# A change to a kernel

A Trainium2 kernel in raw Bass. Each change is traced through the code before it is run; then its result is given, and at the end why.

## The inputs

From the reference program:

~~~python
D_MODEL = 1024
BATCH = 1
SEQ = 512
DEPTH = 1
N_META = 16
GRID_W = 64
MLA_HEADS = 8
MLA_NOPE = 64
MLA_ROPE = 32
MLA_V = 64
MLA_QK = MLA_NOPE + MLA_ROPE
Q_LORA = 384
KV_LORA = 256
NA_HEADS = 8
NA_HEAD_DIM = 64
NA_MAX_ROWS = 8
NA_KW = 16
D_FF = 2816
Q_BLOCK = 128
ROPE_THETA = 10000.0
EPS = 1e-6
MLA_WIDTH = MLA_HEADS * MLA_V
NA_WIDTH = NA_HEADS * NA_HEAD_DIM
IN_SPLITS = (Q_LORA, KV_LORA, MLA_ROPE, NA_WIDTH, NA_WIDTH, NA_WIDTH, D_MODEL, D_MODEL)
IN_WIDTH = Q_LORA + KV_LORA + MLA_ROPE + 3 * NA_WIDTH + 2 * D_MODEL
kernel_name = 'hybrid_mla_natten_macaron_block'
_drawn_inputs = setup_inputs
def setup_inputs(seed: int = 0) -> dict:
    key = jax.random.key(seed)
    ks = jax.random.split(key, 24)
    def dense(k, shape, fan_in):
        return jax.random.normal(k, shape, jnp.float32) * fan_in ** -0.5
    def gain(k, shape):
        return 1.0 + 0.02 * jax.random.normal(k, shape, jnp.float32)
    L = DEPTH
    return {
        'x': jax.random.normal(ks[0], (BATCH, SEQ, D_MODEL), jnp.float32),
        'meta_tokens': jax.random.normal(ks[1], (N_META, D_MODEL), jnp.float32),
        'ffn1_norm': gain(ks[2], (L, D_MODEL)),
        'ffn1_w_gate': dense(ks[3], (L, D_MODEL, D_FF), D_MODEL),
        'ffn1_w_up': dense(ks[4], (L, D_MODEL, D_FF), D_MODEL),
        'ffn1_w_down': dense(ks[5], (L, D_FF, D_MODEL), D_FF),
        'mix_norm': gain(ks[6], (L, D_MODEL)),
        'w_in': dense(ks[7], (L, D_MODEL, IN_WIDTH), D_MODEL),
        'mla_q_a_norm': gain(ks[8], (L, Q_LORA)),
        'mla_w_uq': dense(ks[9], (L, Q_LORA, MLA_HEADS * MLA_QK), Q_LORA),
        'mla_kv_a_norm': gain(ks[10], (L, KV_LORA)),
        'mla_w_ukv': dense(ks[11], (L, KV_LORA, MLA_HEADS * (MLA_NOPE + MLA_V)), KV_LORA),
        'mla_q_head_norm': gain(ks[12], (L, MLA_QK)),
        'mla_k_head_norm': gain(ks[13], (L, MLA_QK)),
        'na_q_head_norm': gain(ks[14], (L, NA_HEAD_DIM)),
        'na_k_head_norm': gain(ks[15], (L, NA_HEAD_DIM)),
        'na_rel_bias': 0.02 * jax.random.normal(ks[16], (L, NA_HEADS, 2 * NA_MAX_ROWS - 1, 2 * NA_KW - 1), jnp.float32),
        'w_branch_a': dense(ks[17], (L, MLA_WIDTH, D_MODEL), MLA_WIDTH),
        'w_branch_b': dense(ks[18], (L, NA_WIDTH, D_MODEL), NA_WIDTH),
        'w_out': dense(ks[19], (L, D_MODEL, D_MODEL), D_MODEL),
        'ffn2_norm': gain(ks[20], (L, D_MODEL)),
        'ffn2_w_gate': dense(ks[21], (L, D_MODEL, D_FF), D_MODEL),
        'ffn2_w_up': dense(ks[22], (L, D_MODEL, D_FF), D_MODEL),
        'ffn2_w_down': dense(ks[23], (L, D_FF, D_MODEL), D_FF),
    }
def setup_inputs(seed=0):
    import zlib
    import numpy as np
    out = dict(_drawn_inputs(seed))
    spreads = {}
    factors = {'ffn1_norm': 6.468,
     'mix_norm': 8.0,
     'mla_q_a_norm': 8.0,
     'mla_kv_a_norm': 8.0,
     'mla_q_head_norm': 8.0,
     'mla_k_head_norm': 8.0,
     'na_q_head_norm': 8.0,
     'na_k_head_norm': 8.0,
     'na_rel_bias': 60.853,
     'ffn2_norm': 20.24}
    for name, (base, spread) in spreads.items():
        noise = np.random.default_rng([zlib.crc32(name.encode()), seed]).standard_normal(out[name].shape)
        drawn = base * np.exp(spread * noise) if base else spread * noise
        out[name] = __import__('jax').numpy.asarray(drawn.astype(out[name].dtype))
    for name, factor in factors.items():
        out[name] = (out[name] * factor).astype(out[name].dtype)
    return out
~~~

## The kernel

This version passes the check below. Parts that the changes do not touch are left out, as marked.

~~~python
from contextlib import ExitStack
import numpy as np
import concourse.bass as bass
from concourse import mybir
F32 = mybir.dt.float32
F32R = mybir.dt.float32r
BF16 = mybir.dt.bfloat16
ALU = mybir.AluOpType
ACT = mybir.ActivationFunctionType
AX = mybir.AxisListType
P = 128
D = 1024
DK = D // P
SEQ = 512
META = 16
T = SEQ + META
HALF = T // 2
FF = 2816
FC = FF // P
EPS = 1e-6
CONSTS = 5
PIECE = 1024
SLOTS = 3
HEADS = 8
PAIRS = HEADS // 2
QK = 96
NOPE = 64
ROPE = 32
HD = 64
QL = 384 // P
KL = 256 // P
ROWS = 8
BLK = 16
NEG = -1e30
G_FFN1, G_MIX, G_FFN2, G_QA, G_KVA, G_NAQ, G_NAK, G_MQ, G_MK = 0, 8, 16, 24, 27, 29, 30, 31, 32
# ... lines 36 to 54 stand in the diff
T_PAIR, FILL_PAIR = 2, 3
# ... lines 56 to 75 stand in the diff
        if isinstance(i, int):
            return start + sum(n in names for step in self.jobs[:i] for n in step) + at
        per = sum(n in names for n in self.jobs[1])
        return start + sum(n in names for n in self.jobs[0]) - per + at + per * i
    def job(self, name, i):
        return self._count(self.j, i, {n for w in self.jobs for n in w}, name) + 1
# ... lines 82 to 92 stand in the diff
    return isinstance(i, int) and i == 0
def block_at(x):
    return (0, META) if x == 0 else (META + P * (x - 1), P)
class Own:
    def __init__(self, eng, semaphore):
        self.eng, self.semaphore = eng, semaphore
        self.base = self.n = self.per = self.i = 0
    def after(self, instruction):
        instruction.then_inc(self.semaphore, 1)
        self.n += 1
        self.eng.wait_ge(self.semaphore, self.base + self.n + (self.per * self.i if self.per else 0))
    def enter(self, per, i):
        self.base, self.n, self.per, self.i = self.base + self.n, 0, per, i
# ... lines 106 to 112 stand in the diff
        def sb(name, shape, dt=F32):
            return ctx.enter_context(nc.sbuf_tensor(name, shape, dt))
        def sem(name):
            return ctx.enter_context(nc.semaphore(name))
        TILE = 4 * T
# ... lines 118 to 121 left out
        def at(name, byte, shape, dt=F32):
            return nc.alloc_sbuf_tensor_at(name, shape, dt, offset=byte)
# ... lines 124 to 145 left out
        pm_lo = at("pm_lo", hid_at + TILE, [META, T], F32R)
        scratch = take(6 * TILE)
        silu = at("silu", scratch, [P, T])
        hid = at("hid", scratch + TILE, [P, T])
# ... lines 150 to 160 stand in the diff
        late = take(2 * TILE + 2 * MASK_W + 8 * (MASK_W + 3 * META))
        cos = at("cos", late, [P, T])
        sin = at("sin", late + TILE, [P, T])
        na_mask = at("na_mask", late + 2 * TILE, [P, MASK_W], BF16)
        na_bias = at("na_bias", late + 2 * TILE + 2 * MASK_W, [P, 2, MASK_W + 3 * META])
# ... lines 166 to 174 left out
        p_lo = at("p_lo", pt_at + 4 * TILE, [P, 4, T], F32R)
        v_hi = at("v_hi", take(20 * P), [P, 5, P], F32R)
        v_lo = at("v_lo", take(20 * P), [P, 5, P], F32R)
        o_at = take(8 * TILE)
# ... lines 179 to 184 stand in the diff
        m_k = at("m_k", next_at + 2 * TILE, [P, 2, T])
        na_v = at("na_v", next_at, [P, T])
        na_q = at("na_q", next_at + TILE, [P, T])
# ... lines 188 to 193 stand in the diff
        lat = at("lat", pt_at, [P, QL + KL, T])
        lat_sq = at("lat_sq", o_at, [P, QL + KL, T])
        o_hi = at("o_hi", mix, [P, 8, T], F32R)
        o_lo = at("o_lo", mix + 8 * TILE, [P, 8, T], F32R)
        g_hi = at("g_hi", mix + 16 * TILE, [P, DK, T], F32R)
        g_lo = at("g_lo", mix + 24 * TILE, [P, DK, T], F32R)
        ps = ctx.enter_context(nc.psum_tensor("ps", [P, 8, 512], F32))
        load_x = [sem(f"load_x{m}") for m in range(DK)]
        load_c = sem("load_c")
        loaded = [sem(f"w_loaded{s}") for s in range(SLOTS)]
        hi_done = sem("w_hi_done")
        lo_done = sem("w_lo_done")
        jobs = sem("pe_jobs")
        free = [sem(f"psum_free{p}") for p in range(4)]
# ... lines 208 to 232 left out
        o_hi_done = sem("o_hi_done")
        o_split = sem("o_split")
# ... lines 235 to 240 stand in the diff
        def pair(p):
            return ps[:, 2 * p:2 * p + 2, 0:HALF]
        def two(ap):
            return ap.rearrange("p (a c) -> p a c", a=2)
        dve = Own(nc.vector, dve_own)
        def wait(eng, semaphore, value):
            if not isinstance(value, int) or value > 0:
                eng.wait_ge(semaphore, value)
        def split_hi(c, i, left):
            s = c % SLOTS
            nc.scalar.wait_ge(loaded[s], 16 * (c // SLOTS + 1 + i))
            wait(nc.scalar, jobs, left)
            nc.scalar.activation(w_hi[:, s, :], w_raw[:, s, :], ACT.Copy).then_inc(hi_done, 1)
        def split_lo(c, i):
            s = c % SLOTS
            nc.vector.wait_ge(hi_done, c + 1 + 3 * i)
            nc.vector.tensor_tensor(w_lo[:, s, :], w_raw[:, s, :], w_hi[:, s, :],
                                    ALU.subtract).then_inc(lo_done, 1)
        def weight(c, k, width=P):
            s = c % SLOTS
            return w_hi[:, s, k * width:(k + 1) * width], w_lo[:, s, k * width:(k + 1) * width]
        def three_passes(dst, w, r, first, last, rows=P):
            for n, (x, y) in enumerate(((w[0], r[0]), (w[0], r[1]), (w[1], r[0]))):
                for a in range(2):
                    mm = nc.tensor.matmul(dst[0:rows, a, :], x, y[:, a * HALF:(a + 1) * HALF],
                                          start=first and n == 0, stop=last and n == 2)
            return mm
        def x_tile(k):
            return x_hi[:, k, :], x_lo[:, k, :]
# ... lines 270 to 345 left out
            def gate(i):
                nc.scalar.wait_ge(jobs, up_job(j, 0, i))
                if not (isinstance(i, int) and i == 0):
                    nc.scalar.wait_ge(free[1], up_prior(b, 1, i - 1) + 1)
                nc.scalar.activation(two(silu[:]), pair(0), ACT.Silu).then_inc(free[0], 1)
# ... lines 351 to 419 left out
        def act_latents(j, b):
            for k in range(6):
# ... lines 422 to 427 left out
                else:
                    nc.scalar.activation(two(lat[:, k - 1, :]), pair(p), ACT.Copy)
                    nc.scalar.activation(two(lat_sq[:, k - 1, :]), pair(p), ACT.Square).then_inc(free[p], 1)
# ... lines 431 to 436 left out
        def dve_latents(j, b):
            for k in range(6):
                split_lo(C_LAT + 3 + k, 0)
            for k, (p, g, tiles) in enumerate(((2, G_QA, range(QL)), (3, G_KVA, range(QL, QL + KL)))):
# ... lines 441 to 443 left out
                for t in tiles:
                    col = g + t - tiles[0]
                    nc.vector.scalar_tensor_tensor(lat[:, t, :], lat[:, t, :], gain[:, col:col + 1], rstd[:],
# ... lines 447 to 453 stand in the diff
            return mm
        def pe_na_part(name, lo, hi, at, c, i):
            p, _, prior = at
            if lo == 0:
                nc.tensor.wait_ge(free[p], prior)
                if name in PARTS:
                    nc.tensor.wait_ge(lo_done, c + 1 + 3 * i)
                elif name == "vt":
                    nc.tensor.sem_inc(small_turn, 1)
            if name == "vt":
                for x in range(5):
                    q0, rows = block_at(x)
                    mm = nc.tensor.transpose(ps[0:rows, 2 * p + (x == 0), P * max(x - 1, 0):P * max(x, 1)],
                                             na_v[:, q0:q0 + rows], mat[:, 0, :])
                mm.then_inc(jobs, 1)
                return
            if name == "st":
                for x in range(5):
                    q0, n = block_at(x)
                    nc.tensor.matmul(ps[0:n, 2 * p, STAT + 2 * x:STAT + 2 * x + 2], sq[:, 1, q0:q0 + n],
                                     mat[:, 1, 0:P:HD], start=True, stop=True)
                for a in range(2):
                    mm = nc.tensor.matmul(pair(p)[:, a, :], mat[:, 1, :], sq[:, 0, a * HALF:(a + 1) * HALF],
# ... lines 477 to 483 left out
        def act_na_part(name, at, c, i, n, buffers_read):
            p, job, _ = at
            nc.scalar.wait_ge(jobs, job)
            if name == "vt":
                nc.scalar.activation(val[:, 1:5, ds(P * n, P)], ps[:, 2 * p, :].rearrange("p (x f) -> p x f", f=P),
                                     ACT.Copy)
                nc.scalar.activation(val[0:META, 0, ds(P * n, P)], ps[0:META, 2 * p + 1, 0:P],
                                     ACT.Copy).then_inc(free[p], 1)
                return
            if name == "v":
                nc.scalar.activation(two(na_v[:]), pair(p), ACT.Copy).then_inc(free[p], 1)
            elif name == "st":
                nc.scalar.activation(q_rms[:, 1:5, :],
                                     ps[:, 2 * p, STAT + 2:STAT + 10].rearrange("p (x e) -> p x e", e=2),
                                     ACT.Sqrt, bias=eps[:, 1:2])
                nc.scalar.activation(q_rms[0:META, 0, :], ps[0:META, 2 * p, STAT:STAT + 2],
                                     ACT.Sqrt, bias=eps[0:META, 1:2])
                nc.scalar.wait_ge(rms_read, 2 + 2 * n)
                nc.scalar.activation(two(rms[:]), pair(p), ACT.Sqrt, bias=eps[:, 0:1],
                                     scale=1.0 / HD).then_inc(free[p], 1)
                return
            else:
                if name == "q" and buffers_read is not None:
                    nc.scalar.wait_ge(*buffers_read)
                dst, g, k = (na_q, G_NAQ, 1) if name == "q" else (na_k, G_NAK, 0)
# ... lines 509 to 518 stand in the diff
            if second:
                nc.vector.wait_ge(rms_read, count)
        def dve_na_key(at, n, second):
# ... lines 522 to 524 left out
            if second:
                nc.vector.tensor_tensor(na_k[:], na_k[:], rstd[:], ALU.mult).then_inc(na_k_ready, 1)
                nc.vector.wait_ge(na_k_ready, n + 1)
        def dve_m_key(at, n, e, second):
            if not second:
                nc.vector.wait_ge(free[at[0]], at[2] + 1)
            half_reciprocal(slice(0, QK), second, 2 + 2 * PAIRS + 2 * (2 * n + e + 1))
            if second:
# ... lines 533 to 538 stand in the diff
            nc.tensor.wait_ge(free[p], prior)
            if name == "V0":
                nc.tensor.wait_ge(lo_done, C_V + 1)
            if kind == "V":
                for a, x in enumerate(((0, 1), (2, 3), (4,))[e]):
                    q0, rows = block_at(x)
                    for t in range(KL):
                        mm = token_values(ps[0:rows, 2 * p + a, :], rows, q0, weight(C_V, t, 4 * P),
                                          (lat_hi[:, QL + t, :], lat_lo[:, QL + t, :]), t == 0, t == KL - 1)
            elif kind == "k":
                if e == 0:
                    nc.tensor.wait_ge(up_split, n + 1)
                for t in range(KL):
                    w = [z[:, P * t + NOPE * e:P * t + NOPE * (e + 1)] for z in (up_hi, up_lo)]
                    mm = three_passes(pair(p), w, (lat_hi[:, QL + t, :], lat_lo[:, QL + t, :]), t == 0,
                                      t == KL - 1, NOPE)
            elif kind == "q":
                for t in range(QL):
                    first = KL * P + 2 * QK * t + QK * e
                    w = [z[:, first:first + QK] for z in (up_hi, up_lo)]
                    mm = three_passes(pair(p), w, (lat_hi[:, t, :], lat_lo[:, t, :]), t == 0, t == QL - 1, QK)
            elif kind == "z":
                for x in range(5):
                    q0, rows = block_at(x)
# ... lines 563 to 618 left out
        def act_up_hi(n):
            nc.scalar.wait_ge(up_loaded, 16 * (n + 1))
            nc.scalar.activation(up_hi[:], up_raw[:], ACT.Copy).then_inc(up_hi_done, 1)
        def dve_up_lo(n):
            nc.vector.wait_ge(up_hi_done, n + 1)
            nc.vector.tensor_tensor(up_lo[:], up_raw[:], up_hi[:], ALU.subtract).then_inc(up_split, 1)
        def pool_up_load(n, job):
            if n:
                nc.gpsimd.wait_ge(jobs, job)
            nc.gpsimd.dma_start(up_raw[:], up_weights[n]).then_inc(up_loaded, 16)
        BEGIN = ("q", "k", "v", "st", "vt")
        def begin_at(j, b, name):
            k = (*BEGIN, "R0").index(name)
            return k % 4, j + 1 + k, b[k % 4] + k // 4
        def pe_begin(j, b):
# ... lines 634 to 639 left out
            pe_m_part("R0", begin_at(j, b, "R0"), 0)
        def act_begin(j, b):
            for k, name in enumerate(BEGIN):
                act_na_part(name, begin_at(j, b, name), C_NA + k, 0, 0, None)
                if name == "q":
# ... lines 645 to 665 stand in the diff
            nc.vector.wait_ge(rot_ready, 1)
        class Sync:
            def __init__(self, name):
                self.q_hi, self.q_lo = sem(f"{name}_split_hi"), sem(f"{name}_split_lo")
                self.bias = sem(f"{name}_exp_bias")
                self.exp = sem(f"{name}_exp")
                self.prob = sem(f"{name}_prob")
                self.p_hi = sem(f"{name}_p_hi")
                self.scale = sem(f"{name}_scale")
        na_sync, m_sync = Sync("na"), Sync("mla")
        def steps(eng, body):
# ... lines 677 to 692 left out
        def pe_attention(mla, y, plan):
# ... lines 694 to 731 left out
            def values(name, i, step):
# ... lines 733 to 746 left out
                for bank, base, _, parts in groups:
                    for k, (a, q0, w) in enumerate(parts):
                        rows = slice(0, META if a == 0 else P)
                        hi, lo = (pm_hi[:].unsqueeze(1), pm_lo[:].unsqueeze(1)) if a == 0 else (p_hi, p_lo)
                        for t, (l, r) in enumerate(((v_hi, hi), (v_hi, lo), (v_lo, hi))):
                            mm = nc.tensor.matmul(ps[0:m, bank, q0 - base:q0 - base + w], l[rows, a, 0:m],
                                                  r[rows, max(a - 1, 0), q0:q0 + w], start=k == 0 and t == 0,
                                                  stop=k == len(parts) - 1 and t == 2)
                mm.then_inc(jobs, 1)
            def step(i):
                for name, lo, hi in plan.work[pair_of(i)]:
# ... lines 758 to 761 left out
                        scores(int(name[1]), i)
                    elif name[0] == "T":
# ... lines 764 to 771 stand in the diff
            for name in ("T8p", "T9p"):
                transposes(name, PAIRS, PAIRS - 1)
            values("PVp", PAIRS, PAIRS - 1)
# ... lines 775 to 782 left out
        def act_attention(mla, y, plan):
            def split(e, i):
                if e:
                    nc.scalar.wait_ge(jobs, plan.job("S4", i))
                elif not at_start(i):
                    nc.scalar.wait_ge(jobs, plan.job("S9", i - 1))
                if mla:
                    nc.scalar.wait_ge(m_key_normed, 2 * i + e + 1)
                    nc.scalar.wait_ge(m_done, 2 * i + e + 1)
                else:
                    nc.scalar.wait_ge(na_k_ready, i + 1)
                for src, hi, _ in split_q_k(mla, e):
                    nc.scalar.activation(hi, src, ACT.Copy).then_inc(y.q_hi, 1)
# ... lines 796 to 808 left out
            def hi_of_transposed(name, i, step):
# ... lines 810 to 816 left out
                nc.scalar.activation(pm_hi[:, q0:q0 + n], ps[0:META, 2 * p + 1, 0:n],
                                     ACT.Copy).then_inc(y.p_hi, 1)
            def output(name, i, pair_no):
                e = 1 if name == "PVp" else 0
                rows = slice(HD * e, HD * e + HD)
                nc.scalar.wait_ge(jobs, plan.job(name, i))
# ... lines 823 to 828 left out
            def step(i):
                split(0, i)
                if mla and not (isinstance(i, int) and i == PAIRS - 1):
                    act_up_hi(i + 1)
# ... lines 833 to 838 stand in the diff
                        if not at_start(i):
                            nc.scalar.wait_ge(jobs, plan.job("PVp", i))
                        nc.scalar.activation(v_hi[:], val[:, :, ds(P * i, P)], ACT.Copy).then_inc(y.q_hi, 1)
                    elif name == ".s":
# ... lines 843 to 850 stand in the diff
                    elif name[0] == "S":
                        exp(int(name[1]), i)
                    elif name[0] == "T":
                        hi_of_transposed(name, i, before)
                    elif name[:2] == "PV":
# ... lines 856 to 860 left out
        def prob_free(eng, plan, u, i):
            user = PROB_USER[u]
            if user in ("T6", "T7"):
                if not at_start(i):
                    eng.wait_ge(jobs, plan.job(user, i - 1))
            elif user[-1] != "p" or not at_start(i):
                eng.wait_ge(jobs, plan.job(user, i))
        def blocks(p, count, n):
            return ps[:, 2 * p, 0:P * count].rearrange("p (k q) -> p k q", q=P)[:, :, 0:n]
        def dve_attention(mla, y, plan):
            def split(e, i):
                first = splits_per_step(mla) * i + 3 * e
                for k, (src, hi, lo) in enumerate(split_q_k(mla, e)):
                    nc.vector.wait_ge(y.q_hi, first + k + 1)
                    nc.vector.tensor_tensor(lo, src, hi, ALU.subtract).then_inc(y.q_lo, 1)
# ... lines 876 to 901 left out
            def normalise(u, i):
# ... lines 903 to 910 left out
                nc.vector.tensor_scalar(prob[0:n, PROB[u], 0:w], prob[0:n, PROB[u], 0:w], exp_rec[0:n, u:u + 1], None,
                                        ALU.mult).then_inc(y.prob, 1)
            def lo_of_transposed(name, i, step):
# ... lines 914 to 916 left out
                nc.vector.wait_ge(y.p_hi, UNITS * step + u + 1)
# ... lines 918 to 921 left out
                nc.vector.tensor_tensor(pm_lo[:, q0:q0 + n], ps[0:META, 2 * p + 1, 0:n],
                                        pm_hi[:, q0:q0 + n], ALU.subtract).then_inc(free[p], 1)
            def step(i):
                if not at_start(i):
                    normalise(9, i - 1)
                nc.vector.reciprocal(q_scale[:], q_rms[:]).then_inc(y.scale, 1)
                nc.vector.wait_ge(y.scale, i + 1)
# ... lines 929 to 934 stand in the diff
                        u = int(name[1])
                        top(u, i)
                        if u > 0:
                            normalise(u - 1, i)
                    elif name == ".vs":
                        nc.vector.wait_ge(y.q_hi, splits_per_step(mla) * i + 3)
                        nc.vector.tensor_tensor(v_lo[:], val[:, :, ds(P * i, P)], v_hi[:],
                                                ALU.subtract).then_inc(y.q_lo, 1)
                    elif name == ".s":
# ... lines 944 to 953 stand in the diff
                        lo_of_transposed(name, i, before)
                    elif name[:2] == "PV":
                        continue
            per = 2 * UNITS + 2 if mla else UNITS
            dve.enter(per - 1, 0)
# ... lines 959 to 968 left out
        def pool_na_bias():
            def head(e, i):
# ... lines 971 to 977 left out
                if not at_start(i):
                    nc.gpsimd.wait_ge(na_sync.bias, UNITS * (i - 1) + 5 * e + 5)
                nc.gpsimd.wait_ge(bias_loaded, 16 * ROWS * (2 * i + e + 1))
                m0, b0 = 0, META
                for lo, hi in ((1, 3), (0, 3), (0, 2)):
                    w = P * (hi - lo)
                    nc.gpsimd.tensor_tensor(na_bias[:, e, b0:b0 + w], raw_bias[:, P * lo:P * hi],
                                            na_mask[:, m0:m0 + w], ALU.add).then_inc(bias_ready, 1)
                    m0, b0 = m0 + w, b0 + w + META
            def step(i):
                head(0, i)
                head(1, i)
            nc.gpsimd.wait_ge(pool_ready, 3)
            nc.gpsimd.wait_ge(load_c, 16 * CONSTS)
# ... lines 992 to 1047 stand in the diff
                nc.tensor.wait_ge(lo_done, c + 1)
                nc.tensor.wait_ge(free[p], b[p] + m // 4)
                for t in range(DK):
                    if m == 0:
                        nc.tensor.wait_ge(g_split, t + 1)
                    mm = three_passes(pair(p), weight(c, t), (g_hi[:, t, :], g_lo[:, t, :]), t == 0, t == DK - 1)
                mm.then_inc(jobs, 1)
# ... lines 1055 to 1057 left out
        def dve_out(j, b):
            for m in range(DK):
                nc.vector.wait_ge(jobs, j + 1 + m)
                nc.vector.tensor_tensor(two(h[:, m, :]), pair(m % 4), two(h[:, m, :]), ALU.add).then_inc(free[m % 4], 1)
                split_lo(C_OUT + 3 + m, 0)
        def more(b, *n):
            return [x + y for x, y in zip(b, n)]
        b1, j1 = [0, 0, 1, 0], 1
# ... lines 1066 to 1076 stand in the diff
        @block.sync
        def _(sp):
            def load_piece(c, i=0):
                s = c % SLOTS
                wait(sp, lo_done, c - 2 + 3 * i)
                sp.dma_start(w_raw[:, s, :], weights[ds(c + 3 * i)].rearrange("a p e -> (a p) e")).then_inc(loaded[s], 16)
            for m in range(DK):
                sp.dma_start(h[:, m, :], xT[m]).then_inc(load_x[m], 16)
            for c in range(SLOTS):
                load_piece(c)
            sp.dma_start(gain[:], gains).then_inc(load_c, 16)
            sp.dma_start(mat[:], mats).then_inc(load_c, 16)
            sp.dma_start(cos[NOPE:QK, :], rope[0]).then_inc(load_c, 16)
            sp.dma_start(sin[NOPE:QK, :], rope[1]).then_inc(load_c, 16)
            sp.dma_start(na_mask[:], mask).then_inc(load_c, 16)
# ... lines 1092 to 1160 left out
        def _(pool):
# ... lines 1162 to 1164 left out
            pool_up_load(0, 0)
            pool_ffn(0)
# ... lines 1167 to 1172 stand in the diff
    return real
def column_pieces(w):
    n = w.shape[1] // P
    return w.reshape(DK, P, n, P).transpose(2, 1, 0, 3).reshape(n, P, PIECE)
def ffn_pieces(gate, up, down):
    g, u, d = column_pieces(gate), column_pieces(up), down.reshape(FC, P, D)
    order = [g[0], u[0]]
# ... lines 1180 to 1187 left out
def mixer_pieces(a):
    w = a["w_in"][0]
    lat, na, gates = w[:, :640], w[:, 672:2208], w[:, 2208:]
    rot = np.zeros((D, P), np.float32)
# ... lines 1192 to 1203 stand in the diff
    whole = [a[n][0].reshape(-1, P) for n in ("ffn1_norm", "mix_norm", "ffn2_norm", "mla_q_a_norm", "mla_kv_a_norm")]
    heads = [np.tile(a[n][0], 2)[None] for n in ("na_q_head_norm", "na_k_head_norm")]
    heads += [np.concatenate([a[n][0], np.zeros(P - QK, np.float32)])[None] for n in ("mla_q_head_norm", "mla_k_head_norm")]
    return np.ascontiguousarray(np.concatenate(whole + heads).T)
# ... lines 1208 to 1215 left out
def rotary_tables(real):
# ... lines 1217 to 1220 left out
    return np.stack([np.tile(f(angle), (2, 1)) for f in (np.cos, np.sin)]).astype(np.float32)
def window_mask():
    parts = []
    for x in (1, 2, 4):
        lo, hi = NA_KEYS[x]
# ... lines 1226 to 1239 left out
def kernel(**inputs):
# ... lines 1241 to 1246 left out
    arrays = {
# ... lines 1248 to 1253 left out
        "mask": window_mask(),
        "bias": bias_diagonals(a["na_rel_bias"][0]),
    }
    nc = bacc.Bacc("TRN2", target_bir_lowering=False, num_devices=1)
# ... lines 1258 to 1264 stand in the diff
    return result[None]
~~~

## The check

Each version is built for the chip and then run in the instruction-level simulator with its race detector on. The run must end, and the outputs must be finite and agree with the reference within bounds. A version can fail by a data race, a semaphore race, a deadlock, NaN or inf, wrong values, a read of memory that it has not written, or a refusal by the build. The simulator fills memory that was never written with NaN and refuses most reads of bytes that still belong to an earlier tile. The race detector takes semaphore waits and drains, with what follows from them, as order. Queue order serves between TensorE's matmuls and transposes, except in the row-tile case below; on another engine it does not order a compute instruction's write after an earlier compute instruction's read, whatever the distance. It also counts as data races, when nothing orders them, two engines on one PSUM bank and 32-partition quadrant, reads included; two matmuls from different row tiles of one tiling mode into one bank and quadrant; and two Pool instructions in which different Q7 cores both read or both write the same 16 partitions, the cores being counted from each operand's start partition. A wait on an engine's compute instruction covers its earlier compute instructions. Most reads of SBUF or PSUM bytes last written under another tensor's name are refused, padding included.

## Change 1, to the kernel above

~~~diff
--- before.py
+++ after.py
@@ -36,19 +36,19 @@
 C_FFN1 = 0
 C_LAT = C_FFN1 + 3 * FC
 C_NA = C_LAT + 6
-C_V = C_NA + 3 * PAIRS
-C_GATE = C_V + 1
-C_OUT = C_GATE + 3 * DK
-C_FFN2 = C_OUT + DK
-N_PIECES = C_FFN2 + 3 * FC
 UP_W = KL * P + QL * 2 * QK
-NA_STEP = ("T8p q:0:2 S0 T9p q:2:5 S1 PVp q:5:8 S2 .q .vs T0 k:0:2 S3 T1 k:2:5 S4 T2 k:5:8 S5 .k T3 v:0:1 S6 T4 v:1:3 "
-           "S7 PV0 T5 v:3:6 S8 v:6:8 .v T6 st S9 .st T7 vt .vt .na .nb")
-M_STEP = ("S0 T8p k0 .k0 T9p S1 q0 .q0 PVp S2 T0 z0 .z0 S3 .vs T1 t0 .t0 .a0 S4 .b0 .s T2 k1 .k1 T3 S5 q1 .q1 S6 T4 z1 .z1 S7 PV0 T5 "
-          "t1 .t1 .a1 S8 T6 .b1 S9 T7")
+NA_FIRST = ("q:0:2 S0 q:2:5 S1 q:5:8 S2 .q .vs T0 k:0:2 S3 T1 k:2:5 S4 T2 k:5:8 S5 .k T3 v:0:1 S6 T4 v:1:3 "
+            "S7 PV0 T5 v:3:6 S8 v:6:8 .v T6 st S9 .st T7 vt .vt .na .nb")
+NA_STEP = ("T8p q:0:4 S0 T9p q:4:8 S1 .q PVp k:0:4 S2 .vs T0 k:4:8 S3 .k T1 st v:0:3 S4 .st T2 v:3:6 S5 T3 .na v:6:8 S6 .v T4 .nb vt "
+           "g0:0:2 .vt S7 PV0 T5 g0:2:5 S8 g0:5:8 T6 .g0 g1:0:4 S9 T7 g1:4:8 .g1 g2:0:8 .g2")
+M_FIRST = ("S0 k0 .k0 S1 q0 .q0 S2 T0 z0 .z0 S3 .vs T1 t0 .t0 .a0 S4 .b0 .s T2 k1 .k1 T3 S5 q1 .q1 S6 T4 z1 .z1 S7 PV0 T5 "
+           "t1 .t1 .a1 S8 T6 .b1 S9 T7 g0:0:8 .g0")
+M_STEP = ("S0 T8p k0 .k0 T9p S1 q0 .q0 PVp S2 T0 z0 .z0 S3 .vs T1 t0 .t0 .a0 g0:0:4 S4 .b0 .s T2 g0:4:8 .g0 k1 .k1 T3 S5 q1 .q1 S6 T4 z1 .z1 S7 PV0 T5 "
+          "t1 .t1 .a1 g1:0:4 S8 T6 .b1 g1:4:8 .g1 S9 T7 g2:0:8 .g2")
 NA_LAST = ("T8p k0 .k0 S0 T9p q0 .q0 S1 PVp S2 T0 z0 .z0 S3 .vs T1 t0 .t0 .a0 S4 T2 .b0 V0 .V0 S5 T3 V1 .V1 S6 T4 V2 .V2 S7 PV0 T5 k1 .k1 S8 T6 "
            "q1 .q1 S9 T7 z1 .z1 t1 .t1 .a1 .b1")
-M_LAST = "T8p S0 T9p S1 PVp S2 T0 S3 .vs T1 S4 .s T2 S5 T3 S6 T4 S7 PV0 T5 S8 T6 S9 T7"
+M_LAST = ("T8p g0:0:2 S0 T9p g0:2:4 S1 PVp g0:4:6 S2 T0 g0:6:8 S3 .vs .g0 T1 g1:0:2 S4 .s T2 g1:2:4 S5 T3 g1:4:6 S6 T4 g1:6:8 S7 .g1 PV0 T5 "
+          "g2:0:4 S8 T6 g2:4:8 S9 .g2 T7")
 DRAIN = "T8p T9p PVp"
 S_PAIR = {"S0": 0, "S1": 1, "S2": 0, "PVp": 1, "S3": 0, "S4": 1, "S5": 0, "S6": 1, "S7": 0, "PV0": 1,
           "S8": 0, "S9": 1}
@@ -56,20 +56,28 @@
 UNITS = 10
 PROB = (0, 1, 2, 0, 1, 2, 0, 1, 2, 3)
 PROB_USER = ("T6", "T7", "T8p", "T0", "T1", "T2", "T3", "T4", "T5", "T9p")
-PARTS = {"v": DK, "q": DK, "k": DK}
+PARTS = {n: DK for n in ("v", "q", "k", "g0", "g1", "g2")}
+STREAM = [n for order in (NA_FIRST, NA_STEP, NA_STEP, NA_LAST, M_FIRST, M_STEP, M_STEP, M_LAST)
+          for n in (x.split(":")[0] for x in order.split() if x == "V0" or x.split(":")[1:2] == ["0"])]
+C_STEPS = C_NA + 3
+C_V = C_STEPS + STREAM.index("V0")
+C_BRANCH = C_STEPS + len(STREAM)
+C_OUT = C_BRANCH + DK
+C_FFN2 = C_OUT + DK
+N_PIECES = C_FFN2 + 3 * FC
 NA_KEYS = ((0, 0), (0, 2), (0, 3), (1, 4), (2, 4))
 def psum_pair(name):
     return S_PAIR[name] if name in S_PAIR else T_PAIR if name[0] == "T" else FILL_PAIR
 class Plan:
-    def __init__(self, j, b, step, last):
-        self.j, self.b = j, b
+    def __init__(self, j, b, c, g, first, step, last):
+        self.j, self.b, self.c, self.g = j, b, c, g
         work = [[(n, int(lo or 0), int(hi or 1)) for n, lo, hi in ((x + "::").split(":")[:3] for x in o.split())]
-                for o in (step, last, DRAIN)]
-        first = [w for w in work[0] if w[0][-1] != "p"]
-        self.work = [first, work[0], work[0], work[1], work[2]]
+                for o in (first, step, last, DRAIN)]
+        self.work = [work[0], work[1], work[1], work[2], work[3]]
         self.jobs = [[n for n, lo, hi in w if hi == PARTS.get(n, 1) or (lo, hi) == (0, 1) and n not in PARTS]
                      for w in self.work]
         self.jobs = [[n for n in names if n[0] != "."] for names in self.jobs]
+        self.pieces = [[n for n in names if n in PARTS or n == "V0"] for names in self.jobs]
     def _count(self, start, i, names, name):
         here = [n for n in self.jobs[i if isinstance(i, int) else 1] if n in names]
         at = here.index(name) if name in here else len([n for n in here if n in names])
@@ -82,11 +90,23 @@
     def prior(self, name, i):
         p = psum_pair(name)
         return self._count(self.b[p], i, {n for w in self.jobs for n in w if psum_pair(n) == p}, name)
+    def _place(self, start, i, steps, name):
+        if isinstance(i, int):
+            return start + sum(map(len, steps[:i])) + steps[i].index(name), 0
+        return start + len(steps[0]) - len(steps[1]) + steps[1].index(name), len(steps[1])
+    def piece(self, name, i):
+        c, per = self._place(self.c, i, self.pieces, name)
+        assert per % SLOTS == 0
+        return c, per // SLOTS * i if per else 0
+    def gate(self, name, i):
+        g, per = self._place(self.g, i, [[n for n in w if n[0] == "g"] for w in self.pieces], name)
+        return g + per * i if per else g
     def at(self, name, i):
         return psum_pair(name), self.job(name, i), self.prior(name, i)
     def after(self):
         every = [n for w in self.jobs for n in w]
-        return [self.b[p] + sum(psum_pair(n) == p for n in every) for p in range(4)], self.j + len(every)
+        return ([self.b[p] + sum(psum_pair(n) == p for n in every) for p in range(4)], self.j + len(every),
+                self.c + sum(map(len, self.pieces)), self.g + sum(n[0] == "g" for n in every))
 def ds(start, n=1):
     return slice(start, start + n) if isinstance(start, int) else bass.ds(start, n)
 def at_start(i):
@@ -106,7 +126,7 @@
     def leave(self, steps):
         assert self.n == self.per, (self.n, self.per)
         self.base, self.n, self.per = self.base + self.per * steps, 0, 0
-def build(nc, weights, up_weights, xT, gains, mats, rope, mask, bias, out):
+def build(nc, weights, up_weights, xT, gains, mats, rope, mask, bias, gates, out):
     n_pieces = weights.shape[0]
     assert n_pieces == N_PIECES
     with ExitStack() as ctx:
@@ -150,11 +170,7 @@
         xs = at("xs", scratch + 2 * TILE, [P, 2, T])
         sq = at("sq", scratch + 4 * TILE, [P, 2, T])
         prob = at("prob", scratch, [P, 4, T])
-        gate_a = at("gate_a", scratch, [P, T])
-        gate_b = at("gate_b", scratch + TILE, [P, T])
-        part_a = at("part_a", scratch + 2 * TILE, [P, T])
-        part_b = at("part_b", scratch + 3 * TILE, [P, T])
-        merged = at("merged", scratch + 4 * TILE, [P, T])
+        gated = [at(f"gated{k}", scratch + n * TILE, [P, 2, T]) for k, n in ((0, 4), (1, 0))]
         rms = at("rms", take(TILE), [P, T])
         rstd = at("rstd", take(TILE), [P, T])
         MASK_W = sum(P * (b - a) for a, b in (NA_KEYS[1], NA_KEYS[2], NA_KEYS[4]))
@@ -179,6 +195,7 @@
         o = at("o", o_at, [P, 8, T])
         na_s = [at(f"na_{n}", o_at + (4 + k) * TILE, [P, T], F32R)
                 for k, n in enumerate(("q_hi", "q_lo", "k_hi", "k_lo"))]
+        gate_m = at("gate_m", o_at + 7 * TILE, [P, T])
         raw_bias = at("raw_bias", take(12 * P), [P, 3 * P])
         next_at = take(4 * TILE)
         m_q = at("m_q", next_at, [P, 2, T])
@@ -188,6 +205,7 @@
         na_k = at("na_k", next_at + 3 * TILE, [P, T])
         up_hi = at("up_hi", take(4 * UP_W), [P, UP_W], F32R)
         up_lo_at = take(4 * UP_W)
+        gate_na = at("gate_na", up_lo_at - 4 * UP_W, [P, T])
         up_raw = at("up_raw", up_lo_at, [P, UP_W])
         up_lo = at("up_lo", up_lo_at, [P, UP_W], F32R)
         assert place[0] <= nc.sbuf_usable_end
@@ -235,6 +253,10 @@
         g_ready = sem("g_ready")
         g_hi_done = sem("g_hi_done")
         g_split = sem("g_split")
+        gate_copied = sem("gate_copied")
+        gate_stored = sem("gate_stored")
+        gate_loaded = [sem(f"gate_loaded{k}") for k in range(2)]
+        gate_ready = sem("gate_ready")
         bias_loaded = sem("bias_loaded")
         bias_ready = sem("bias_ready")
         hid_split = sem("hid_split")
@@ -447,7 +469,6 @@
                                                    ALU.mult, ALU.mult).then_inc(lat_normed, 1)
                 nc.vector.wait_ge(lat_normed, tiles[-1] + 1)
         STAT = 272
-        NEXT = C_NA + 3
         def token_values(dst, n, q0, w, lt, first, last):
             for k, (l, m) in enumerate(((lt[0], w[0]), (lt[1], w[0]), (lt[0], w[1]))):
                 mm = nc.tensor.matmul(dst, l[:, q0:q0 + n], m, start=first and k == 0, stop=last and k == 2)
@@ -509,10 +530,8 @@
                 nc.scalar.activation(two(dst[:]), pair(p), ACT.Copy, scale=gain[:, g:g + 1])
                 nc.scalar.activation(two(sq[:, k, :]), pair(p), ACT.Square).then_inc(free[p], 1)
             split_hi(c + 3, i, job)
-        def dve_na_part(name, at, c, i, n):
-            p, _, prior = at
-            if name in PARTS:
-                split_lo(c + 3, i)
+        def ahead(piece):
+            return piece[0] + SLOTS, piece[1]
         def half_reciprocal(rows, second, count):
             cols = slice(HALF * second, HALF * (second + 1))
             nc.vector.reciprocal(rstd[rows, cols], rms[rows, cols]).then_inc(rms_read, 1)
@@ -533,6 +552,14 @@
                 nc.vector.tensor_tensor(m_k[0:QK, e, :], m_k[0:QK, e, :], rstd[0:QK, :],
                                         ALU.mult).then_inc(m_key_normed, 1)
                 nc.vector.wait_ge(m_key_normed, 2 * n + e + 1)
+        def act_gate(name, plan, i, buffer):
+            (p, job, _), (c, k), g = plan.at(name, i), plan.piece(name, i), plan.gate(name, i)
+            nc.scalar.wait_ge(jobs, job)
+            wait(nc.scalar, gate_stored, 16 * g)
+            nc.scalar.activation(two(buffer[:]), pair(p), ACT.Copy).then_inc(free[p], 1)
+            split_hi(c + 3, k, job)
+            nc.scalar.wait_ge(free[p], plan.prior(name, i) + 1)
+            nc.scalar.dma_start(gates[ds(g)].rearrange("a p t -> (a p) t"), buffer[:]).then_inc(gate_stored, 16)
         def pe_m_part(name, at, n):
             p, _, prior = at
             kind, e = name[0], int(name[1])
@@ -645,21 +672,19 @@
                     for t in range(QL + KL):
                         nc.scalar.wait_ge(lat_normed, QL if t < QL else QL + KL)
                         nc.scalar.activation(lat_hi[:, t, :], lat[:, t, :], ACT.Copy).then_inc(lat_hi_done, 1)
-            act_up_hi(0)
         def act_rotary_squares(j_stat):
             nc.scalar.wait_ge(jobs, j_stat)
             nc.scalar.activation(sq[NOPE:QK, 0, :], rot_sq[NOPE:QK, :], ACT.Copy)
         def dve_begin(j, b):
-            dve_na_part("q", begin_at(j, b, "q"), C_NA, 0, 0)
+            split_lo(C_NA + 3, 0)
             for t in range(QL + KL):
                 nc.vector.wait_ge(lat_hi_done, t + 1)
                 nc.vector.tensor_tensor(lat_lo[:, t, :], lat[:, t, :], lat_hi[:, t, :],
                                         ALU.subtract).then_inc(lat_split, 1)
-            for k, name in enumerate(BEGIN[1:], 1):
-                dve_na_part(name, begin_at(j, b, name), C_NA + k, 0, 0)
+            for k in (1, 2):
+                split_lo(C_NA + 3 + k, 0)
             for second in (False, True):
                 dve_na_key(begin_at(j, b, "st"), 0, second)
-            dve_up_lo(0)
             p, job, _ = begin_at(j, b, "R0")
             nc.vector.wait_ge(jobs, job)
             dve_turn(rot_k[NOPE:QK, :], p, rot_ready)
@@ -764,8 +789,8 @@
                         transposes(name, i, before)
                     elif name[:2] == "PV":
                         values(name, i, before)
-                    elif name in ("v", "q", "k", "st", "vt"):
-                        pe_na_part(name, lo, hi, plan.at(name, i), NEXT + "qkvs".index(name[0]), i)
+                    elif name in PARTS or name in ("st", "vt"):
+                        pe_na_part(name, lo, hi, plan.at(name, i), *(plan.piece(name, i) if name in PARTS else (0, 0)))
                     else:
                         pe_m_part(name, plan.at(name, i), i + 1 if mla else 0)
             steps(nc.tensor, step)
@@ -833,6 +858,10 @@
                 if not mla and isinstance(i, int) and i == PAIRS - 1:
                     nc.scalar.wait_ge(rot_ready, 1)
                     act_rotary_squares(plan.job("st", PAIRS - 2))
+                    nc.scalar.wait_ge(gate_stored, 16 * plan.gate("g2", PAIRS - 2) + 16)
+                    act_up_hi(0)
+                if mla and isinstance(i, int) and i == PAIRS - 1:
+                    nc.scalar.wait_ge(gate_stored, 16 * plan.gate("g0", i))
                 for name, lo, hi in plan.work[pair_of(i)]:
                     before = i - 1 if name[-1] == "p" else i
                     if name == ".vs":
@@ -843,8 +872,12 @@
                         split(1, i)
                     elif name[0:2] in (".a", ".b", ".n"):
                         continue
+                    elif name[:2] == ".g":
+                        last = isinstance(i, int) and i == PAIRS - 1
+                        act_gate(name[1:], plan, i, gate_m if mla and not last else gate_na)
                     elif name in (".q", ".k", ".st", ".v", ".vt"):
-                        act_na_part(name[1:], plan.at(name[1:], i), NEXT + "qkvs".index(name[1]), i, i + 1,
+                        act_na_part(name[1:], plan.at(name[1:], i),
+                                    *(plan.piece(name[1:], i) if name[1:] in PARTS else (0, 0)), i + 1,
                                     next_free(mla, y, name, i))
                     elif name[0] == ".":
                         act_m_part(name[1:], plan.at(name[1:], i), i + 1 if mla else 0, next_free(mla, y, name, i))
@@ -929,6 +962,8 @@
                 split(0, i)
                 if mla and not (isinstance(i, int) and i == PAIRS - 1):
                     dve_up_lo(i + 1)
+                if not mla and isinstance(i, int) and i == PAIRS - 1:
+                    dve_up_lo(0)
                 for name, lo, hi in plan.work[pair_of(i)]:
                     before = i - 1 if name[-1] == "p" else i
                     if name[0] == "S":
@@ -944,10 +979,13 @@
                         split(1, i)
                     elif name in (".na", ".nb"):
                         dve_na_key(plan.at("st", i), i + 1, name == ".nb")
+                    elif name[:2] == ".g":
+                        split_lo(*ahead(plan.piece(name[1:], i)))
                     elif name[:2] in (".a", ".b"):
                         dve_m_key(plan.at("z" + name[2], i), i + 1 if mla else 0, int(name[2]), name[1] == "b")
                     elif name in (".q", ".k", ".st", ".v", ".vt"):
-                        dve_na_part(name[1:], plan.at(name[1:], i), NEXT + "qkvs".index(name[1]), i, i + 1)
+                        if name[1:] in PARTS:
+                            split_lo(*ahead(plan.piece(name[1:], i)))
                     elif name[0] == ".":
                         dve_m_part(name[1:], plan.at(name[1:], i), i + 1 if mla else 0)
                     elif name[0] == "T":
@@ -992,56 +1030,63 @@
             step(0)
             with nc.gpsimd.Fori(1, PAIRS) as i:
                 step(i)
+        O_ORDER = (4, 5, 6, 7, 0, 1, 2, 3)
         def pe_merge(j, b):
-            with nc.tensor.Fori(0, DK) as i:
-                for p in range(4):
-                    c = C_GATE + min(p, 2)
-                    nc.tensor.wait_ge(lo_done, c + 1 + 3 * i)
-                    nc.tensor.wait_ge(free[p], b[p] + i)
-                    if p < 2:
-                        for t in range(DK):
-                            mm = three_passes(pair(p), weight(c, t), x_tile(t), t == 0, t == DK - 1)
-                    else:
-                        if p == 2:
-                            nc.tensor.wait_ge(o_split, 8)
-                        for t in range(4):
-                            k = 4 * (3 - p) + t
-                            mm = three_passes(pair(p), weight(c, 4 * (p - 2) + t), (o_hi[:, k, :], o_lo[:, k, :]),
-                                              t == 0, t == 3)
+            for m in range(DK):
+                c = C_BRANCH + m
+                nc.tensor.wait_ge(lo_done, c + 1)
+                for e in range(2):
+                    p = 2 * (m % 2) + e
+                    nc.tensor.wait_ge(free[p], b[p] + m // 2)
+                    for t in range(4):
+                        if m == 0:
+                            nc.tensor.wait_ge(o_split, 4 * e + t + 1)
+                        k = O_ORDER[4 * e + t]
+                        mm = three_passes(pair(p), weight(c, 4 * e + t), (o_hi[:, k, :], o_lo[:, k, :]),
+                                          t == 0, t == 3)
                     mm.then_inc(jobs, 1)
+        def pool_gate_load(j_sq, j_prob):
+            for m in range(DK):
+                nc.gpsimd.wait_ge(gate_stored, 32 * (m + 1))
+                if m == 0:
+                    nc.gpsimd.wait_ge(jobs, j_sq)
+                elif m == 1:
+                    nc.gpsimd.wait_ge(jobs, j_prob)
+                else:
+                    nc.gpsimd.wait_ge(g_split, m - 1)
+                nc.gpsimd.dma_start(gated[m % 2][:], gates[2 * m:2 * m + 2].rearrange("a p t -> p a t")).then_inc(
+                    gate_loaded[m % 2], 16)
         def act_merge(j, b):
+            def sigmoid(m):
+                nc.scalar.wait_ge(gate_loaded[m % 2], 16 * (m // 2 + 1))
+                nc.scalar.activation(gated[m % 2][:], gated[m % 2][:], ACT.Sigmoid).then_inc(gate_ready, 1)
             nc.scalar.wait_ge(free[1], b[1])
-            for t in range(8):
+            for t in O_ORDER:
                 nc.scalar.activation(o_hi[:, t, :], o[:, t, :], ACT.Copy).then_inc(o_hi_done, 1)
-            with nc.scalar.Fori(0, DK) as i:
-                for p, gate in enumerate((gate_a, gate_b)):
-                    nc.scalar.wait_ge(jobs, j + 1 + p + 4 * i)
-                    nc.scalar.wait_ge(free[2 + p], b[2 + p] + i)
-                    nc.scalar.activation(two(gate[:]), pair(p), ACT.Sigmoid).then_inc(free[p], 1)
-                    split_hi(C_GATE + 3 + p, i, j + 1 + p + 4 * i)
-                nc.scalar.wait_ge(g_ready, i + 1)
-                nc.scalar.activation(g_hi[:, ds(i), :].rearrange("p a t -> p (a t)"), merged[:],
-                                     ACT.Copy).then_inc(g_hi_done, 1)
-                split_hi(C_GATE + 5, i, j + 4 + 4 * i)
+            sigmoid(0)
+            for m in range(DK):
+                if m + 1 < DK:
+                    sigmoid(m + 1)
+                split_hi(C_BRANCH + 3 + m, 0, j + 2 + 2 * m)
+                nc.scalar.wait_ge(g_ready, m + 1)
+                nc.scalar.activation(g_hi[:, m, :], gated[m % 2][:, 0, :], ACT.Copy).then_inc(g_hi_done, 1)
         def dve_merge(j, b):
-            for t in range(8):
-                nc.vector.wait_ge(o_hi_done, t + 1)
+            for n, t in enumerate(O_ORDER):
+                nc.vector.wait_ge(o_hi_done, n + 1)
                 nc.vector.tensor_tensor(o_lo[:, t, :], o[:, t, :], o_hi[:, t, :], ALU.subtract).then_inc(o_split, 1)
-            with nc.vector.Fori(0, DK) as i:
-                split_lo(C_GATE + 3, i)
-                split_lo(C_GATE + 4, i)
-                for p, (part, gate) in enumerate(((part_a, gate_a), (part_b, gate_b))):
-                    nc.vector.wait_ge(jobs, j + 3 + p + 4 * i)
-                    nc.vector.wait_ge(free[p], b[p] + 1 + i)
-                    nc.vector.tensor_tensor(two(part[:]), pair(2 + p), two(gate[:]), ALU.mult).then_inc(free[2 + p], 1)
-                nc.vector.wait_ge(free[2], b[2] + 1 + i)
-                nc.vector.wait_ge(free[3], b[3] + 1 + i)
-                nc.vector.tensor_tensor(merged[:], part_a[:], part_b[:], ALU.add).then_inc(g_ready, 1)
-                nc.vector.wait_ge(g_hi_done, i + 1)
-                nc.vector.tensor_tensor(g_lo[:, ds(i), :].rearrange("p a t -> p (a t)"), merged[:],
-                                        g_hi[:, ds(i), :].rearrange("p a t -> p (a t)"),
-                                        ALU.subtract).then_inc(g_split, 1)
-                split_lo(C_GATE + 5, i)
+            for m in range(DK):
+                both, p = gated[m % 2], 2 * (m % 2)
+                nc.vector.wait_ge(gate_ready, m + 1)
+                for e in range(2):
+                    nc.vector.wait_ge(jobs, j + 1 + e + 2 * m)
+                    nc.vector.tensor_tensor(two(both[:, e, :]), pair(p + e), two(both[:, e, :]),
+                                            ALU.mult).then_inc(free[p + e], 1)
+                nc.vector.wait_ge(free[p], b[p] + 1 + m // 2)
+                nc.vector.wait_ge(free[p + 1], b[p + 1] + 1 + m // 2)
+                nc.vector.tensor_tensor(both[:, 0, :], both[:, 0, :], both[:, 1, :], ALU.add).then_inc(g_ready, 1)
+                split_lo(C_BRANCH + 3 + m, 0)
+                nc.vector.wait_ge(g_hi_done, m + 1)
+                nc.vector.tensor_tensor(g_lo[:, m, :], both[:, 0, :], g_hi[:, m, :], ALU.subtract).then_inc(g_split, 1)
         def pe_out(j, b):
             for m in range(DK):
                 c, p = C_OUT + m, m % 4
@@ -1066,11 +1111,11 @@
         b2, j2 = after_ffn(b1, j1)
         b_lat, j_lat = more(b2, 0, 0, 1, 0), j2 + 1
         b_na, j_na = more(b_lat, 2, 2, 2, 2), j_lat + 8
-        na_plan = Plan(j_na + 6, more(b_na, 2, 2, 1, 1), NA_STEP, NA_LAST)
-        b_mla, j_mla = na_plan.after()
-        m_plan = Plan(j_mla, b_mla, M_STEP, M_LAST)
-        b_mrg, j_mrg = m_plan.after()
-        b_out, j_out = more(b_mrg, DK, DK, DK, DK), j_mrg + 4 * DK
+        na_plan = Plan(j_na + 6, more(b_na, 2, 2, 1, 1), C_STEPS, 0, NA_FIRST, NA_STEP, NA_LAST)
+        m_plan = Plan(*(na_plan.after()[k] for k in (1, 0, 2, 3)), M_FIRST, M_STEP, M_LAST)
+        b_mrg, j_mrg, c_mrg, n_gates = m_plan.after()
+        assert (c_mrg, n_gates) == (C_BRANCH, 2 * DK)
+        b_out, j_out = more(b_mrg, DK // 2, DK // 2, DK // 2, DK // 2), j_mrg + 2 * DK
         b3, j3 = more(b_out, 2, 2, 2, 2), j_out + DK
         b4, j4 = more(b3, 0, 0, 1, 0), j3 + 1
         block = ctx.enter_context(nc.Block())
@@ -1167,6 +1212,7 @@
             pool_na_bias()
             for n in range(1, PAIRS):
                 pool_up_load(n, na_plan.job("q1", PAIRS - 1) if n == 1 else m_plan.job("q1", n - 2))
+            pool_gate_load(m_plan.job("z1", PAIRS - 2), m_plan.job("T7", PAIRS - 1))
             pool_ffn(1)
 def token_order():
     real = np.arange(SEQ).reshape(8, 4, 16).transpose(1, 0, 2).reshape(-1)
@@ -1192,12 +1238,12 @@
     rot[:, NOPE:QK] = w[:, 640:672]
     pieces = [column_pieces(rot), column_pieces(lat)]
     q, k, v = (column_pieces(na[:, 512 * n:512 * n + 512]) for n in range(3))
-    pieces.append(np.stack([q, k, v], 1).reshape(-1, P, PIECE))
-    ukv = a["mla_w_ukv"][0].reshape(KL, P, HEADS, 2, NOPE)
-    pieces.append(ukv[:, :, :, 1].transpose(1, 0, 2, 3).reshape(1, P, PIECE))
-    ga, gb = column_pieces(gates[:, :D]), column_pieces(gates[:, D:])
-    ab = column_pieces(np.concatenate([a["w_branch_a"][0], a["w_branch_b"][0]]))
-    pieces.append(np.stack([ga, gb, ab], 1).reshape(-1, P, PIECE))
+    ukv = a["mla_w_ukv"][0].reshape(KL, P, HEADS, 2, NOPE)[:, :, :, 1]
+    values = ukv.transpose(1, 0, 2, 3).reshape(1, P, PIECE)
+    gate = np.stack([column_pieces(gates[:, :D]), column_pieces(gates[:, D:])], 1).reshape(-1, P, PIECE)
+    queue = {"q": iter(q), "k": iter(k), "v": iter(v), "g": iter(gate), "V": iter(values)}
+    pieces.append(np.stack([next(queue[n[0]]) for n in ["q", "k", "v"] + STREAM]))
+    pieces.append(column_pieces(np.concatenate([a["w_branch_a"][0], a["w_branch_b"][0]])))
     pieces.append(column_pieces(a["w_out"][0]))
     return np.concatenate(pieces)
 def gain_columns(a):
@@ -1258,7 +1304,8 @@
     args = [nc.dram_tensor(n, v.shape, mybir.dt.from_np(v.dtype), kind="ExternalInput").ap()
             for n, v in arrays.items()]
     outT = nc.dram_tensor("outT", (DK, P, SEQ), F32, kind="ExternalOutput").ap()
-    build(nc, *args, outT)
+    gates = nc.dram_tensor("gates", (2 * DK, P, T), F32, kind="Internal").ap()
+    build(nc, *args, gates, outT)
     got = run_bass_kernel_spmd(nc, [arrays], core_ids=[0]).results[0]["outT"].reshape(D, SEQ)
     result = np.empty((SEQ, D), np.float32)
     result[real] = got.T
~~~

### Trace

1. Hunks in order.
- Orders: `NA_FIRST`, `M_FIRST` are new; parts `g0`, `g1`, `g2` join FILL pair 3.
- `STREAM` orders the weight pieces; `C_V` moves and `C_BRANCH` is new. `Plan` gains `c`, `g`, `piece`, `gate`.
- `gated0`, `gated1` lie in `scratch`; `gate_m` at `o_at + 7 * TILE`; `gate_na` on `up_hi`. New semaphores: `gate_copied`, `gate_stored`, `gate_loaded`, `gate_ready`.
- `act_gate` copies a gate out and stores it to DRAM `gates`; `act_up_hi(0)`, `dve_up_lo(0)` move to the last neighbourhood step.
- The merge is unrolled; Pool loads the gates back. Host pieces are reordered.

2. Do the pieces line up? `STREAM` has 3+6+6+1+1+3+3+3 = 26 names. `C_FFN2` is C_NA+3+26+8+8 = C_NA+45; before it was C_NA+12+1+24+8 = C_NA+45. So `N_PIECES` is unchanged. `C_V` is C_STEPS+15 and the first MLA gate is `na_plan.c` + 16 = C_V+1. Host data come from the same list, with gates as A0, B0, A1, B1. These agree.

3. Loop indices. For the NA body `_place` gives C_STEPS+3-6+idx with factor 6, so i=1, idx=0 is C_STEPS+3 and i=2 is C_STEPS+9. `piece` returns `per // SLOTS * i` = 2i and the users multiply by 3: correct. MLA: start+1-3+idx+3i, so i=1 gives start+1. Gates: NA 0..5, M_FIRST 6, M_STEP 7..12, M_LAST 13..15, total 16 as asserted.

4. `_count` for a symbolic `i-1` at i=1 assumes that the tails of the first and body orders match. Do they? NA_FIRST has 24 jobs and NA_STEP 30. `job("S9", i-1)` becomes start+24-30+26+1 = start+21, while S9 of step 0 is start+22. The wait is one too small.

5. Does that expose the `q_hi` overwrite? ACT ends step 0 with `.vt`, whose `nc.scalar.wait_ge(jobs, job)` is start+24, beyond S9. The split comes afterwards on the same engine, so S9 has read. For T7 the formula gives start+22 against 23; ACT passed `.vt`, and DVE passed `lo_of_transposed("T7")`, whose `wait_ge(y.p_hi, ...)` follows ACT's wait on T7. T6 gives start+20, exact.

6. The same for MLA: M_FIRST ends S9, T7, g0 and M_STEP ends S9, T7, g2, so S9 is exact. T6 has 4 to the end against 5, one too small, but ACT has waited for g0 in `.g0` and DVE for T6 and T7. The small values are harmless for the printed users. At i=2 the formula is exact, and at step 3 integers are used.

7. `act_gate`: `wait(nc.scalar, gate_stored, 16 * g)` precedes the copy, so at most one store is in flight. The copy increments `free[3]`, and `wait_ge(free[p], plan.prior(name, i) + 1)` precedes the DMA. The Trainium skill ("DMA: Bandwidth & Descriptors") says only a full 16 proves landing, and that DMAs in flight sharing a semaphore are unsafe; here they never overlap. ACT is an allowed HWDGE issuer. At i=1, g0 the wait value is 0, harmless.

8. `gate_na` over `up_hi`: 2112 bytes in 3328. It is used in NA steps 1 and 2; before `act_up_hi(0)` ACT waits 16*5+16 = 96, all six stores. DVE forms `up_lo` after `up_hi_done`, and PE k0 waits `up_split` 1. In M_LAST it is used again; the last `up_hi` readers, q1 and k1 of MLA step 2, precede g0's job. No cycle: ACT reaches `act_up_hi(0)` on its own past stores and on `st` of step 2.

9. `gate_m` over `o[7]` and `k_lo`: the first MLA gate job follows the last NA score. Before pair 3's output ACT waits 16*13 = 208, stores 0..12. MLA output uses `o` rows 4..7, as the branch order `O_ORDER` confirms. The last step uses `gate_na`. Closed.

10. NA reordering. `st` now precedes `v`: its PE wait on `free[3]` counts q and k, so both `sq` halves are written. `.st` on ACT comes after exp 0 of that step, hence after DVE's reciprocal of `q_rms`. `.na` waits for ACT's statistic. `vt` follows `v` on `free[3]`. ACT rewrites `na_v` in `.v` only after having waited for the earlier `vt`.

11. Deadlock among T and S? `T0` needs unit 0, normalised while DVE handles S1; in NA_STEP T0 follows S2. T6 follows S8, T7 follows S9. Exp units 3 to 8 need T0 to T5, each earlier than S3 to S8. PE g1 in M_LAST needs `.g0`, which on ACT follows S3 and `.vs`; those need S3 and PVp, already issued. No cycle.

12. Scratch reuse. `gated0` covers `sq` (scratch+4..6 tiles); Pool waits `m_plan.job("z1", 2)`, the last statistics job. Could t1 use `sq` as a temporary? The bodies of `act_m_part` and `dve_m_part` are left out. `gated1` covers `prob` slots 0 and 1; it waits T7 of step 3, while T8p and T9p use slots 2 and 3.

13. Pool's gate loads: m=0 waits 32, m=7 waits 256 = 16*16. Load m≥2 waits `g_split` m-1, the last reader of the same buffer at m-2; DVE's `g_lo` has waited `g_hi_done`, so ACT's read is in too. `gate_loaded[m % 2]` 16*(m//2+1) matches.

14. Merge: pairs 0,1 then 2,3, `free[p]` base + m//2, jobs j+1+e+2m. The sum waits both `free` increments, which are its own products. ACT's `g_hi` waits `g_ready`, DVE's `g_lo` waits that. ACT runs `sigmoid(m+1)` before `g_hi(m)`: load m+1 needs `g_split` m, made by iteration m-1, so no cycle. `split_hi` waits j+2+2m, both halves read. The base for the out stage is +4 per pair, +16 jobs: right. `O_ORDER` matches `o_split` 4e+t+1.

15. Weighing: the short `S9` and `T7` waits are the riskiest, and they close through `.vt` and `p_hi`. The riskiest new access is the Pool load onto `sq`, ordered by `z1`, with the rotary temporaries unseen. The printed lines give no fault, so the forecast is a pass.

Verdict before the run: it passes the check (chance of passing: 77 in 100).

### Result

The version deadlocked.

~~~text
DeadlockException: Deadlock detected!
simulate(): machine quiescent with 7 timeline(s) still parked — deadlock:
  Core 0: PE waits for ACT, ACT waits for DVE, DVE waits for PE.
  The program has branches, so an instruction said to be still to come may never run.
  Core 0: PE is stuck at I-1767 (RegisterAlu, just before kernel.py:287): psum_free3 (Sem118) is 76 and must be >= 77. ACT I-5442 (Activation, kernel.py:531) adds 1 on each pass of its loop, and ACT is stuck in that loop at I-5507; 59 more instructions would add to it.
  Core 0: ACT is stuck at I-5507 (Activation, kernel.py:832): na_exp_bias (Sem159) is 14 and must be >= 15. DVE I-6992 (TensorReduce, kernel.py:933) adds 1 on each pass of its loop, and DVE is stuck in that loop at I-7089; 19 more instructions would add to it.
  Core 0: DVE is stuck at I-7089 (RegisterAlu, just before kernel.py:929): pe_jobs (Sem114) is 272 and must be >= 273. PE I-1551 (Matmult, kernel.py:756) adds 1 on each pass of its loop, and PE is stuck in that loop at I-1767; 209 more instructions would add to it.
  Core 0: PL is stuck at I-8676 (FusedRegOps, just before kernel.py:1022): na_exp_bias (Sem159) is 14 and must be >= 15. DVE I-6992 (TensorReduce, kernel.py:933) adds 1 on each pass of its loop, and DVE is stuck in that loop at I-7089; 19 more instructions would add to it.
  Core 0: SP is stuck at I-8567 (FusedRegOps, just before kernel.py:1127): w_lo_done (Sem113) is 83 and must be >= 84. DVE I-7027 (TensorTensor, kernel.py:279) adds 1 on each pass of its loop, and DVE is stuck in that loop at I-7089; 38 more instructions wou
~~~

## Trying a fix

No step found this. `na_exp_bias` at 14, ten units per step, puts ACT at unit 4 of step 1. DVE needs `pe_jobs` 273 and has 272: with S4 thirteenth in `NA_STEP`, PE has issued `st` but not S4. PE is at `v:0:3`, which waits `psum_free3` 77; `.q` and `.k` gave 76, and `.st` must give the next. The changed `NA_STEP` puts `.st` behind S4, so ACT meets `exp(4)` first: it needs DVE's `top(4)`, hence S4, which PE issues after `v:0:3`. The cycle closes. Pool and SP follow; SP's line is cut. A repair must free pair 3 before ACT's exp of S4, so `.st` moves ahead of `v:0:3`, which keeps the early statistics. Every other fill in the printed orders is evacuated before a score behind its successor.

~~~diff
--- before.py
+++ after.py
@@ -40,5 +40,5 @@
 NA_FIRST = ("q:0:2 S0 q:2:5 S1 q:5:8 S2 .q .vs T0 k:0:2 S3 T1 k:2:5 S4 T2 k:5:8 S5 .k T3 v:0:1 S6 T4 v:1:3 "
             "S7 PV0 T5 v:3:6 S8 v:6:8 .v T6 st S9 .st T7 vt .vt .na .nb")
-NA_STEP = ("T8p q:0:4 S0 T9p q:4:8 S1 .q PVp k:0:4 S2 .vs T0 k:4:8 S3 .k T1 st v:0:3 S4 .st T2 v:3:6 S5 T3 .na v:6:8 S6 .v T4 .nb vt "
+NA_STEP = ("T8p q:0:4 S0 T9p q:4:8 S1 .q PVp k:0:4 S2 .vs T0 k:4:8 S3 .k T1 st .st v:0:3 S4 T2 v:3:6 S5 T3 .na v:6:8 S6 .v T4 .nb vt "
            "g0:0:2 .vt S7 PV0 T5 g0:2:5 S8 g0:5:8 T6 .g0 g1:0:4 S9 T7 g1:4:8 .g1 g2:0:8 .g2")
 M_FIRST = ("S0 k0 .k0 S1 q0 .q0 S2 T0 z0 .z0 S3 .vs T1 t0 .t0 .a0 S4 .b0 .s T2 k1 .k1 T3 S5 q1 .q1 S6 T4 z1 .z1 S7 PV0 T5 "
~~~

ACT now reaches `.st` after T1 with only the `st` job and the previous step's `rms_read` to wait for, so pair 3 is freed, `v:0:3` starts and S4 follows. Names with a dot are not counted, so no job or `free` count moves; `q_rms` is rewritten after exp 3, still behind DVE's reciprocal. The remaining risk is what the deadlock hid: the MLA gates, the Pool load onto `sq` and the left-out bodies. A pass is likelier than not. Chance of passing: 72 in 100.

The patched version passed the check.

The pass confirms that `.st` behind S4 closed the cycle, and shows that the deadlock hid no later fault that this check reports; a chip run was not made. The bodies of `exp` and `top` are left out: that ACT waits there for DVE, and DVE for PE, is read from the messages. The patch cures it by moving one token and adds no wait. PE's own order is unchanged, for `v:0:3`, and S4 after it, already stood behind the evacuation of `st`; only ACT's order moves. The word "must" in the try is too strong: by the printed orders, moving `v:0:3` behind S4 would also break this cycle, since S4 would then be issued before PE waits for `.st` (not run). The symbolic counts that steps 4 to 6 found one short at i=1 (`S9` and `T7` in the neighbourhood plan, `T6` in the MLA plan) deserve mending, though waits for the same or later jobs, which the engines have passed by then, cover them.

## Why change 1 failed

The rule comes from the code: each engine takes its tokens in list order, and a fill part may start only once the evacuation of the previous part has freed its pair. That evacuation must therefore not stand, on the engine that runs it, behind a token that waits for a job PE issues after the start; here the engine is ACT and the token is S4. The removed `NA_STEP` kept to this with `st S9 .st T7 vt`. The Trainium skill's page "Debugging Trainium Hangs" names unsatisfiable semaphore waits as a cause of hangs, so a chip would hang too (not run).

The trace in hindsight. Step 11 went wrong. It asked only about "Deadlock among T and S" plus one MLA gate, and concluded "No cycle" without pairing each fill part with the evacuation of the fill part before it. Step 10 looked at this very spot, "`st` now precedes `v`", and checked what `st` waits for and what the statistic reads, but not what `v:0:3` waits for. The printed `if lo == 0:` with `nc.tensor.wait_ge(free[p], prior)` decides it. The job counts in steps 4 to 6 recount correctly; they concern buffer order, not this wait. The ranking in step 15 therefore chose a short wait and the Pool load as the main risks and missed a stall certain on every schedule; its sentence "The printed lines give no fault" falls with step 11. The patched version left both as they were and passed.

To carry over. When a per-engine order list is rearranged, take each part that starts on a shared PSUM pair and check that, on the engine that runs it, the previous part's evacuation token stands before any token that waits, directly or through another engine, for a job PE issues after that start, since that engine will wait for that job first.
